# A change to a kernel

A Trainium2 kernel in raw Bass. Each change is traced through the code before it is run; then its result is given, and at the end why.

## The inputs

From the reference program:

~~~python
D_MODEL = 2048
BATCH = 1
SEQ = 256
DEPTH = 1
ATTN_WIDTH = D_MODEL // 2
HEAD_DIM = 64
N_Q_HEADS = ATTN_WIDTH // HEAD_DIM
N_KV_HEADS = 2
GROUP = N_Q_HEADS // N_KV_HEADS
KV_WIDTH = N_KV_HEADS * HEAD_DIM
WINDOW = 128
BLOCK = 128
RNN_WIDTH = D_MODEL - ATTN_WIDTH
RNN_HEAD_DIM = 128
N_RNN_HEADS = RNN_WIDTH // RNN_HEAD_DIM
CHUNK = 64
MIX_WIDTH = ATTN_WIDTH + RNN_WIDTH
D_FF = 4 * D_MODEL
IN_WIDTH = ATTN_WIDTH + 2 * KV_WIDTH + 4 * RNN_WIDTH
SPLITS = tuple(int(s) for s in np.cumsum([ATTN_WIDTH, KV_WIDTH, KV_WIDTH,
                                           RNN_WIDTH, RNN_WIDTH, RNN_WIDTH]))
EPS = 1e-6
DEPTH_2 = 2
MIX = D_MODEL
D_MLA = MIX // 2
D_CONV = MIX - D_MLA
N_HEADS = 8
NOPE_DIM = 128
ROPE_DIM = 64
V_DIM = D_MLA // N_HEADS
QK_DIM = NOPE_DIM + ROPE_DIM
Q_LORA = 512
KV_LORA = 256
ROPE_THETA = 10000.0
Q_BLOCK = 128
CONV_K = 31
IN_COLS = Q_LORA + KV_LORA + ROPE_DIM + D_MLA + 2 * D_CONV + D_CONV
_drawn_inputs = setup_inputs
def setup_inputs(seed=0):
    out = dict(first_inputs(seed))
    for name, value in second_inputs(seed + 1).items():
        if name != "x":
            out[name + "_2"] = value
    return out
def setup_inputs(seed=0):
    import zlib
    import numpy as np
    out = dict(_drawn_inputs(seed))
    spreads = {}
    factors = {'rnn_lb_logits': 8.0,
     'ada_b_2': 4.919,
     'norm_g_2': 3.803,
     'q_lat_g_2': 8.0,
     'kv_lat_g_2': 8.0,
     'q_norm_g_2': 8.0,
     'k_norm_g_2': 8.0,
     'glu_b_2': 8.0,
     'dw_b_2': 8.0,
     'conv_ln_g_2': 5.493,
     'conv_ln_b_2': 8.0,
     'b_pw_2': 8.0}
    for name, (base, spread) in spreads.items():
        noise = np.random.default_rng([zlib.crc32(name.encode()), seed]).standard_normal(out[name].shape)
        drawn = base * np.exp(spread * noise) if base else spread * noise
        out[name] = __import__('jax').numpy.asarray(drawn.astype(out[name].dtype))
    for name, factor in factors.items():
        out[name] = (out[name] * factor).astype(out[name].dtype)
    return out
~~~

## The kernel

This version passes the check below. Parts that the changes do not touch are left out, as marked.

~~~python
from contextlib import ExitStack
import numpy as np
import concourse.bass as bass
from concourse import mybir
F32 = mybir.dt.float32
F32R = mybir.dt.float32r
U32 = mybir.dt.uint32
I32 = mybir.dt.int32
ACT = mybir.ActivationFunctionType
ALU = mybir.AluOpType
AX = mybir.AxisListType
EPS = 1e-6
# ... lines 13 to 15 left out
NHL = 4
LAG = 4
# ... lines 18 to 20 left out
def columns():
# ... lines 22 to 65 left out
        tt = np.array([b * 2 * m + m + i for b in range(64 // m) for i in range(m)])[None, :]
# ... lines 67 to 89 left out
        self.e, self.signals, self.passed = e, signals, {}
    def wait_ge(self, name, value):
        if self.passed.get(name, 0) < value:
            self.passed[name] = value
            self.e.wait_ge(self.signals[name], value)
def step(nk):
    return max(2, nk // 2)
class Course:
# ... lines 98 to 108 left out
    def start(self, strand):
        self.strands.append(strand)
        return strand
# ... lines 112 to 129 left out
    def begin(self, n):
        for j in range(n.first, n.first + n.count):
            _, _, nk, w, _ = self.halves[j]
# ... lines 133 to 153 left out
        self.first, self.count, self.k0, self.kts, self.width = first, count, k0, kts, width
        self.pair, self.taken, self.before, self.done = pair, taken, before, first + count
        self.staggered, self.onto = staggered, onto
def weight_course(t):
# ... lines 158 to 164 left out
    def weights(tensor, which, k0=0, k1=None, pair=None):
        nonlocal turn
        kts, widths = sizes[tensor]
        for g in which:
# ... lines 169 to 171 left out
            for k in range(k0, k1 or kts, 8 if tensor == "w_up" else 4):
                nk = 8 if tensor == "w_up" else min(4, kts - k)
# ... lines 174 to 212 left out
    group, first, stored, taken, before = {}, 0, 0, 0, {}
    for tensor, g, k0, k1, kts, w, pair in order:
        count = (k1 - k0) // (4 if tensor == "w_up" else 2)
        mark = None
        if k1 == kts:
# ... lines 218 to 221 left out
                mark = ("g_mul", 8 * int(tensor[7]) + 2 * g + 2)
# ... lines 223 to 228 left out
            elif tensor == "w_down" and g >= 6:
                mark = ("y_gain", 2 * g + 2)
            elif tensor == "w_up":
# ... lines 232 to 235 left out
        staggered = (tensor, g) in (("w_out", 3), ("w_down", 7)) or (tensor[:6] == "w_out2" and g == 3)
        n = Group(first, count, k0, kts, w, pair, mark, None if k0 else before.get(pair), staggered,
                  tensor == "w_down" and g >= 6)
        before[pair] = mark
        group[(tensor, g) if k1 == kts else (tensor, g, "half")] = n
        first += count
    return chunks, group
# ... lines 243 to 249 stand in the diff
    "rope_v rope_t up_low up_sum up_relu up_sq up_h up_l "
    "gc uz taps0 taps1 l_sq l_ss l_rms l_root l_mul l_h l_l "
    "q_rope_sq h_sq h_sum h_rope_sum h_ms h_root h_gain h_rot h_sin h_rope h_wide h_apply "
    "a_score a_in a_top a_exp a_add a_probs a_tp a_pt a_pv a_out o_h o_l "
    "n_sum n_part n_mean n_sub n_sq n_ss n_ms n_root n_scale n_silu p_h p_l pw g_mm g_col g_out g_row g_mul x2"
).split()
def tiles(nc, ctx):
    ncol, nconst = columns()[1], constant_places()[1]
# ... lines 258 to 260 left out
    sb(ctx, "X", [128, 2, 2048])
# ... lines 262 to 269 left out
    sb(ctx, "PK", [128, ncol])
    sb(ctx, "CN", [128, nconst])
    sb(ctx, "Y", [128, 2, 2048])
# ... lines 273 to 279 left out
    for i in range(8):
        m[f"PS{i}"] = ctx.enter_context(nc.psum_tensor(f"PS{i}", [128, 512], F32))
# ... lines 282 to 284 left out
        sb(c, "FR", [128, 8, 256])
# ... lines 286 to 288 left out
        sb(c, "VA", [128, 2, 128])
        sb(c, "SINK", [128, 16])
        sb(c, "S", [128, 8, 384])
# ... lines 292 to 294 left out
        sb(c, "LB", [128, 2, 8])
# ... lines 296 to 324 left out
                sb(f, "GT", [128, 2048])
# ... lines 326 to 342 left out
def views(m):
    col, place = columns()[0], constant_places()[0]
    def pk(name):
# ... lines 346 to 356 left out
PAIRS = (0, 4, 1, 5, 2, 6, 3, 7)
TURNED_BY = ((2, 4, 6, 8), (3, 4, 6, 8), (3, 4, 6, 8), (3, 4, 6, 8))
V4 = "p (h c t) -> p h c t"
def tensor_program(e, m, signals, plan):
    chunks, group = plan
    pe = Queue(e, signals)
    pk, cn = views(m)
    ident, ones = cn("ident"), cn("ones")
    bank = [m[f"PS{i}"] for i in range(8)]
    free = {}
    HTh, HTl, Y, VT = m["HTh"], m["HTl"], m["Y"], m["VT"]
# ... lines 368 to 371 left out
    course = Course(chunks, split, adaptive)
    def small():
        b = course.small_bank()
        if b in free:
            pe.wait_ge(*free[b])
        return b
    def mm(b, c0, c1, lhs, rhs, st, sp, rows=slice(0, 128)):
        return e.matmul(bank[b][rows, c0:c1], lhs, rhs, start=st, stop=sp, skip_group_check=True)
    def row_products(bk, cols, rows, tt, ah, al, wh, wl, at, first, final):
# ... lines 381 to 402 stand in the diff
            pe.wait_ge("split", j + 1)
            for kk in range(nk):
                pe.wait_ge(*ready(2 * (j - n.first) + kk))
            op = tile(j, nk, 0)
# ... lines 407 to 412 stand in the diff
            free[2 * n.pair] = free[2 * n.pair + 1] = n.taken
    def products(n, act_h, act_l, ready, cols=None, rows=None, early=None):
        if n.before:
            pe.wait_ge(*n.before)
        if n.pair >= 2 and n.k0 == 0 and not n.onto:
            for b in (2 * n.pair, 2 * n.pair + 1):
                pe.wait_ge(*free[b])
        bk = [bank[2 * n.pair], bank[2 * n.pair + 1]]
        kt = n.k0
        for j, nk in course.begin(n):
            wh, wl, w = m[f"WH{j % NHL}"], m[f"WL{j % NHL}"], n.width
            pe.wait_ge("split", j + 1)
            for kk in range(nk):
                first, final = kt == 0 and not n.onto, kt == n.kts - 1
                ah, al = act_h(kt), act_l(kt)
                if early and j == n.first:
# ... lines 429 to 434 left out
                    pe.wait_ge(*ready(kt))
# ... lines 436 to 441 left out
                pe.wait_ge(*ready(kt))
# ... lines 443 to 455 left out
    def spread_sum(b, of, ready=None):
        for i in range(8):
            if ready:
                pe.wait_ge(*ready(i))
# ... lines 460 to 462 left out
    def joint_products(n, ready, turning):
        if n.before:
            pe.wait_ge(*n.before)
        bk = [bank[2 * n.pair], bank[2 * n.pair + 1]]
        kt = 0
        for j, nk in course.begin(n):
            wh, wl = m[f"WH{j % NHL}"], m[f"WL{j % NHL}"]
            pe.wait_ge("split", j + 1)
            for kk in range(nk):
                if turning and j == n.first and kk == 2:
                    course.beat()
                pe.wait_ge(*ready(kt))
# ... lines 475 to 482 left out
    def keep_warm(n):
        b = 4 + (course.turn + 1) % 4
        pe.wait_ge(*free[b])
# ... lines 486 to 490 left out
    def turn(q):
        for kt in range(16):
            b = small()
            pe.wait_ge("id", 16)
            pe.wait_ge("xs", 8 * q + TURNED_BY[q][kt // 4])
            for tt in range(2):
                op = e.transpose(bank[b][:, 128 * tt:128 * tt + 128], Y[:, tt, 128 * kt:128 * kt + 128], ident)
            op.then_inc(signals["turned"], 1)
            free[b] = ("ht_l", 16 * q + kt + 1) if q < 2 else ("ht_v", 16 * (q - 2) + kt + 1)
            if kt % (4 if q == 1 else 2) == (3 if q == 1 else 1):
                yield
    def h_ready(q):
        return lambda kt: ("ht_l", 16 * q + kt + 1)
    def h_early(q):
        return lambda kt: ("ht_h", 16 + kt + 1) if q < 2 else ("ht_v", 16 * (q - 2) + kt + 1)
    flags = set()
    def attention():
        QA, KA, VA, S = m["QA"], m["KA"], m["VA"], m["S"]
        PT = Y[:, 0, 0:1536].rearrange("p (a b) -> p a b", a=4)
# ... lines 510 to 516 stand in the diff
                        pair.append(small())
                    pe.wait_ge(*group["w_in", 2].taken)
                    pe.wait_ge(*group["w_in", g].taken)
                    for lo, b in zip((0, 64), pair):
                        mm(b, 0, 128, QA[lo:lo + 64, j, 0:128], KA[lo:lo + 64, 0:128], True, False)
                    for k, (lo, b) in enumerate(zip((0, 64), pair)):
                        mm(b, 128, 384, QA[lo:lo + 64, j, 128:256], KA[lo:lo + 64, :], False, True).then_inc(
                            signals["score"], 1)
                        free[b] = ("score_in", 8 * g + n + k + 1)
                if n == 9 and g == 0:
                    b = small()
                    for v in range(2):
# ... lines 529 to 552 stand in the diff
        pe.wait_ge("cn", 16)
        pe.wait_ge("att_sq", 1)
        spread_sum(b, lambda i: S[:, i, 0:256]).then_inc(signals["att_ss"], 1)
        free[b] = ("att_part", 1)
# ... lines 557 to 560 left out
        mm(b, 0, 256, ones, m["MXB"][:, :], True, True).then_inc(signals["att_ss"], 1)
        free[b] = ("att_root", 1)
        yield
        yield
    def recurrence():
        KK = m["KK"]
        for hh in range(2):
# ... lines 568 to 570 left out
            for n in range(20):
                if n == 4:
                    for half in range(2):
                        b = small()
                        pe.wait_ge("r_key", hh + 1)
                        pe.wait_ge(*group["w_in", 5 + hh].taken)
# ... lines 577 to 600 left out
    def head_outputs():
        HS, SR = m["HS"], m["S"][:, :, 0:256]
        VR = Y[:, 1, :].rearrange("p (t d) -> p t d", t=2)
        for hh in range(2):
            AD = flat(m["FR"][:, 4 * hh:4 * hh + 4, :]).rearrange("p (g t) -> p g t", g=8)
            for n in range(7):
                for i in range(2 * n, 2 * n + 2) if n < 2 else ():
# ... lines 608 to 612 left out
                    pe.wait_ge(*group["w_in", 7 + hh].taken)
                    mm(b, 0, 128, v0, AD[:, 2 * i, :], True, True)
                    mm(b, 128, 256, v0, m["AXX"][:, hh, i, :], False, False)
                    mm(b, 128, 256, v1, AD[:, 2 * i + 1, :], False, True).then_inc(signals["r_head"], 1)
# ... lines 617 to 715 left out
    def attend(L):
        QN, QP, KN, KP, V2, S2 = m["QN"], m["QP"], m["KN"], m["KP"], m["V2"], m["S2"]
        PT = flat(VT[:, :, :])[:, 0:768].rearrange("p (a b) -> p a b", a=2)
        while ("scores", L) not in flags:
            yield
        for n in range(26):
            if n % 2 == 0 and n < 16:
                h = n // 2
                lo = 64 * (h % 2)
# ... lines 725 to 777 left out
    def gate_rows(L):
# ... lines 779 to 782 left out
        e.transpose(bank[b][0:16, 0:128], m["MODC"][:, L, 2, :], ident).then_inc(signals["g_mm"], 1)
        free[b] = ("g_col", L + 1)
# ... lines 785 to 815 left out
    for cg in range(3):
# ... lines 817 to 823 left out
    for half in range(2):
        ready = lambda kt: ("up_l", 16 * half + kt // 2 + 1)
        for g in range(16):
            joint_products(group["w_up", 16 * half + g], h, half == 0 and g == 0)
        for cg in range(3 if half else 4):
# ... lines 829 to 831 left out
    for L in range(2):
# ... lines 833 to 861 left out
        for cg in range(2):
            products(group[f"w_out2_{L}", cg, "half"], *mla, rows=(0, 512))
# ... lines 864 to 866 left out
                     lambda kt: ("p_l", 8 * L + kt // 2 + 1), cols=4)
        both = (lambda kt: m["OH"][:, kt, :] if kt < 8 else HTh[:, kt - 8, :],
                lambda kt: m["OL"][:, kt, :] if kt < 8 else HTl[:, kt - 8, :],
# ... lines 870 to 876 stand in the diff
    chunks, group = plan
    dve = Queue(e, signals)
    pk, cn = views(m)
    ident = cn("ident")
    mask_words = cn("masks").bitcast(U32)
    bank = [m[f"PS{i}"] for i in range(8)]
    X, Y, ST, HTh, HTl, VT = m["X"], m["Y"], m["ST"], m["HTh"], m["HTl"], m["VT"]
    MODC, HS, MXB = m["MODC"], m["HS"], m["MXB"]
    col = columns()[0]
    def tt(name, out, a, b, op):
        return e.tensor_tensor(out, a, b, op).then_inc(signals[name], 1)
    def split(j, i, k0, nk, w, final):
        dve.wait_ge("high", j + 1)
        e.tensor_tensor(m[f"WL{j % NHL}"][:, 0:nk * w], m[f"RAW{i % NRAW}"][:, k0 * w:(k0 + nk) * w],
                        m[f"WH{j % NHL}"][:, 0:nk * w].bitcast(F32), ALU.subtract).then_inc(signals["split"], 1)
    def adaptive(i):
# ... lines 893 to 899 left out
        if k == 15:
            a = col[f"ada_b{layer}"][0] + 16 * third
            dve.wait_ge("pk", 16)
            dve.wait_ge("ada", n)
            tt("ada_col", mod, mod, m["PK"][:, a:a + 16], ALU.add)
    course = Course(chunks, split, adaptive)
# ... lines 906 to 908 left out
    def row_sum(slot, width, first, count, *before):
        dve.wait_ge(*before)
        rows[0] += 1
        e.tensor_reduce(ST[:, slot:slot + width], ST[:, first:first + width * count]
                        .rearrange("p (t c) -> p t c", t=width), AX.X, ALU.add).then_inc(signals["mean"], 1)
    def row_rstd(slot, width=1):
        rows[1] += 1
        s = ST[:, slot:slot + width]
        dve.wait_ge("root", rows[1])
        e.reciprocal(s, s).then_inc(signals["rstd"], 1)
        dve.wait_ge("rstd", rows[1])
    def scaled(t, *cs):
        for c in cs:
            e.tensor_scalar(Y[:, t, 512 * c:512 * c + 512], X[:, t, 512 * c:512 * c + 512], ST[:, 54 + t:55 + t], None,
                            ALU.mult).then_inc(signals["xs"], 1)
    def turn(q):
        gain = pk(("mix_pre", "mlp_pre")[q]) if q < 2 else None
        for kt in range(16):
            b = small()
            if q < 2:
                dve.wait_ge("ht_h", 16 * q + kt + 1)
                e.scalar_tensor_tensor(HTl[:, kt, :], b[:, 0:256], gain[:, kt:kt + 1], HTh[:, kt, :].bitcast(F32),
                                       ALU.mult, ALU.subtract).then_inc(signals["ht_l"], 1)
            else:
                dve.wait_ge("ht_v", 16 * (q - 2) + kt + 1)
                tt("ht_l", HTl[:, kt, :], VT[:, kt % 4, :], HTh[:, kt, :].bitcast(F32), ALU.subtract)
# ... lines 935 to 937 left out
    def attention():
        S, MX, SM = m["S"], m["MX"], m["SM"]
        RB, OA = MXB, m["QA"]
        def pairs(v):
            return v.rearrange("p (k j) -> p k j", k=2)
        for g in range(2):
# ... lines 944 to 950 stand in the diff
                    dve.wait_ge("cn", 16)
                    dve.wait_ge("score", 8 * g + n)
                    if g:
# ... lines 954 to 958 left out
                if n == 8:
# ... lines 960 to 962 left out
                    e.tensor_reduce(MX[:, 0, :], S[:, :, PARTS[0]], AX.X, ALU.max).then_inc(signals["top"], 1)
                if n == 9:
                    e.tensor_reduce(MX[:, 1, :], S[:, :, PARTS[1]], AX.X, ALU.max).then_inc(signals["top"], 1)
# ... lines 966 to 976 left out
                if n in (12, 14):
# ... lines 978 to 985 left out
                    for h in (2 * half, 2 * half + 4):
                        for i in range(2):
                            op = e.tensor_tensor(S[:, h:h + 2, PARTS[i]], S[:, h:h + 2, PARTS[i]],
                                                 SM[:, i, h:h + 2].rearrange("p (h o) -> p h o", o=1)
                                                 .broadcast_to([128, 2, PARTS[i].stop - PARTS[i].start]), ALU.mult)
# ... lines 991 to 999 stand in the diff
        course.small_bank()
        yield
        yield
# ... lines 1003 to 1008 left out
        for i in range(8):
            if i == 4:
                yield
            e.scalar_tensor_tensor(OA[:, i, :], OA[:, i, :], pk("attn_gain")[:, i:i + 1], RB[:, :], ALU.mult,
                                   ALU.mult).then_inc(signals["att_out"], 1)
    def forget_bounds():
        dve.wait_ge("pk", 16)
        tt("lb", m["LB"][:, 1, :], pk("lb0"), pk("lb1"), ALU.subtract)
    def recurrence():
# ... lines 1018 to 1039 left out
        for hh in range(2):
# ... lines 1041 to 1047 left out
            for n in range(20):
                if n == 1:
                    dve.wait_ge("r_f", hh + 1)
# ... lines 1051 to 1258 left out
    def heads(L):
        KV, HS, SQR, COS, SIN = m["KV"], m["HS"], m["SQR"], m["COS"], m["SIN"]
        for u, rope, turns in ((2 * L, 1, 1), (2 * L + 1, 4, 5)):
# ... lines 1262 to 1267 left out
            turned = []
# ... lines 1269 to 1385 left out
        cols = slice(512 * cg, 512 * cg + 512)
        tt("y_sum", Y[:, i, cols], bank[2 * n.pair + i][:, :], Y[:, i, cols], ALU.add)
    def gained(r, n, cg, i):
        cols = slice(512 * cg, 512 * cg + 512)
# ... lines 1390 to 1401 left out
            e.scalar_tensor_tensor(x, y, ST[:, 42 + i:43 + i], x, ALU.mult, ALU.add).then_inc(signals["x_up"], 1)
# ... lines 1403 to 1464 left out
    for cg in range(3):
# ... lines 1466 to 1493 left out
    for half in range(2):
# ... lines 1495 to 1501 left out
        for cg in range(4):
# ... lines 1503 to 1508 left out
            for i in range(2) if half and cg < 3 else ():
                if i == 0 and cg < 2:
                    dve.wait_ge("half_done", n.done)
# ... lines 1512 to 1515 left out
    for L in range(2):
# ... lines 1517 to 1526 left out
        dve.wait_ge("x_sq", 8 * L + 20)
        e.memset(m["UV"][:, :, 0:30], 0.0).then_inc(signals["uz"], 1)
        def glued(g, c0):
            n = group[f"w_in2_{L}", g]
            for j, _ in course.begin(n):
                if j < n.done - 1:
                    continue
                dve.wait_ge("half_done", n.done)
                dve.wait_ge("uz", L + 1)
                dve.wait_ge(*group[f"w_in2_{L}", g + 1].taken)
# ... lines 1537 to 1541 left out
                op.then_inc(signals["taken"], 1)
# ... lines 1543 to 1564 left out
        for cg in range(2):
# ... lines 1566 to 1568 left out
        for g in range(2):
            n = group[f"w_pw_{L}", g]
            course.group(n)
            dve.wait_ge("half_done", n.done)
            dve.wait_ge(*group[f"w_in2_{L}", 9].taken)
            for f in range(4):
                op = e.scalar_tensor_tensor(CG[:, 4 * g + f, :],
                                            bank[2 * n.pair + f // 2][:, 256 * (f % 2):256 * (f % 2) + 256],
                                            pk(f"b_pw{L}")[:, 4 * g + f:4 * g + f + 1], CG[:, 4 * g + f, :], ALU.add,
                                            ALU.mult)
            op.then_inc(signals["taken"], 1)
# ... lines 1580 to 1582 left out
        for cg in range(4):
            n = group[f"w_out2_{L}", cg]
            cols = slice(512 * cg, 512 * cg + 512)
            if cg == 3 and L == 0:
                gates(1)
            course.group(n)
            dve.wait_ge("g_row", 16 * L + 16)
# ... lines 1590 to 1595 stand in the diff
                    continue
                for t in range(2) if cg < 3 else (i,):
                    tt("g_mul", Y[:, t, cols], bank[2 * n.pair + t][:, :], m["GT"][:, cols], ALU.mult)
                for t in range(2) if cg < 3 else (i,):
                    dve.wait_ge("g_mul", 8 * L + 2 * cg + t + 1)
                    tt("x2", X[:, t, cols], X[:, t, cols], Y[:, t, cols], ALU.add)
                if cg == 3 and L == 0:
                    if i == 0:
                        course.cut_ahead(1)
                    else:
                        scaled(0, 0, 1)
                    row_sum(54 + i, 1, 44 + 4 * i, 4, "x_sq", 20 + 7 + i)
# ... lines 1608 to 1613 stand in the diff
    pk, cn = views(m)
    bank = [m[f"PS{i}"] for i in range(8)]
    X, Y, ST, HTh, HTl, VT = m["X"], m["Y"], m["ST"], m["HTh"], m["HTl"], m["VT"]
    MODC, HS, MXB = m["MODC"], m["HS"], m["MXB"]
    def split(j, i, k0, nk, w, final):
        act.wait_ge(f"raw{i % NRAW}", 16 * (i // NRAW + 1))
        if j >= NHL:
            act.wait_ge("half_done", j - NHL + 1)
        e.activation(m[f"WH{j % NHL}"][:, 0:nk * w], m[f"RAW{i % NRAW}"][:, k0 * w:(k0 + nk) * w],
# ... lines 1623 to 1625 left out
    course = Course(chunks, split, adaptive)
# ... lines 1627 to 1629 left out
    EPS_COL, EPS_HEADS = ST[:, 61:62], ST[:, 60:61]
    def row_root(slot, width=1):
        rows[0] += 1
        act.wait_ge("mean", rows[0])
        e.activation(ST[:, slot:slot + width], ST[:, slot:slot + width], ACT.Sqrt, scale=1.0 / 2048.0,
                     bias=EPS_COL).then_inc(signals["root"], 1)
    def root_table():
        e.activation(ST[:, 63:64], ST[:, 62:63], ACT.Sqrt)
    def turn(q):
        L = q - 2
        if q < 2:
            act.wait_ge("pk", 16)
# ... lines 1642 to 1645 left out
        for kt in range(16):
            b = small()
            act.wait_ge("turned", 16 * q + kt + 1)
            if q < 2:
                e.activation(HTh[:, kt, :], b[:, 0:256], ACT.Copy, scale=gain[:, kt:kt + 1]).then_inc(
                    signals["ht_h"], 1)
            else:
                e.activation(HTh[:, kt, :], b[:, 0:256], ACT.Identity, scale=ST[:, kt:kt + 1],
                             bias=MODC[:, L, 0, kt:kt + 1])
                if kt >= 4:
                    act.wait_ge("ht_l", 16 * q + kt - 3)
                e.activation(VT[:, kt % 4, :], b[:, 0:256], ACT.Identity, scale=ST[:, kt:kt + 1],
                             bias=MODC[:, L, 0, kt:kt + 1]).then_inc(signals["ht_v"], 1)
# ... lines 1659 to 1661 left out
    def attention():
        S, MX, SM, OA = m["S"], m["MX"], m["SM"], m["QA"]
        PT = Y[:, 0, 0:1536].rearrange("p (a b) -> p a b", a=4)
# ... lines 1665 to 1671 stand in the diff
                for h in (n - 10, n - 6) if 10 <= n < 14 else ():
                    act.wait_ge("top_neg", g + 1)
                    for i in range(2):
                        op = e.activation(S[:, h, PARTS[i]], S[:, h, PARTS[i]], ACT.Exp, bias=MX[:, 2 + i, h:h + 1],
                                          accum_out=SM[:, i, h:h + 1])
                if n == 11:
                    act.wait_ge("soft_sink", 2 * g + 2)
# ... lines 1679 to 1690 stand in the diff
                    e.activation(PT[:, k % 4, :], turned[:, 0:384], ACT.Copy).then_inc(signals["pt"], 1)
                if n == 10 and g == 0:
                    act.wait_ge("va_mm", 1)
                    e.activation(m["VA"][:, :, :], values[:, 0:256].rearrange("p (t d) -> p t d", t=2),
# ... lines 1695 to 1703 stand in the diff
        act.wait_ge("pt_mm", 16)
        e.activation(S[:, :, 0:256], OA[:, :, :], ACT.Square).then_inc(signals["att_sq"], 1)
        yield
# ... lines 1707 to 1714 left out
        e.activation(MXB[:, :], b[:, 0:256], ACT.Sqrt, scale=1.0 / (32 * 1024.0), bias=EPS_COL).then_inc(
            signals["att_root"], 1)
        yield
    def recurrence():
# ... lines 1719 to 1721 left out
        for hh in range(2):
# ... lines 1723 to 1725 left out
            for n in range(20):
                if n == 1:
                    act.wait_ge("r_f", hh + 1)
# ... lines 1729 to 1762 left out
    def head_outputs():
        HS, SR = m["HS"], m["S"][:, :, 0:256]
        for hh in range(2):
            OR = m["FR"][:, 4 * hh:4 * hh + 4, :]
            for n in range(7):
# ... lines 1768 to 1778 left out
                if n == 4:
                    act.wait_ge("r_ss", hh + 1)
                    act.wait_ge("r_wide", 2 * hh)
                    e.activation(HS[0:64, :], b[0:64, 0:256], ACT.Sqrt, scale=1.0 / 128.0, bias=EPS_COL[0:64, :]).then_inc(
# ... lines 1783 to 1812 left out
    def convolution(L, c0):
        UV, UG = m["UV"], m["UG"]
        dw = pk(f"dw_w{L}").rearrange("p (c j) -> p c j", j=31)
        for turn_ in course.tap_steps(L, c0):
            for c in range(c0, c0 + 4) if turn_[0] == 0 else ():
                act.wait_ge(*group[f"w_in2_{L}", c0].taken)
                e.activation(UG[:, c, :], UV[:, c, 0:256], ACT.Identity, scale=dw[:, c, 0:1],
                             bias=pk(f"dw_b{L}")[:, c:c + 1]).then_inc(signals[f"taps{c0 // 4}"], 1)
# ... lines 1821 to 1856 left out
    def heads(L):
        QP, KV, HS, SQR = m["QP"], m["KV"], m["HS"], m["SQR"]
        for u, rope in ((2 * L, 1), (2 * L + 1, 4)):
            while u % 2 and ("queries", L) not in flags:
                yield
            for n in range(11):
# ... lines 1863 to 1881 left out
                if n == 5:
# ... lines 1883 to 1886 left out
                    e.activation(HS[:, :], bank[at][:, 0:256], ACT.Sqrt, scale=1.0 if u % 2 else 1.0 / 192.0,
                                 bias=EPS_HEADS if u % 2 else EPS_COL).then_inc(signals["h_root"], 1)
# ... lines 1889 to 1894 left out
    def attend(L):
        S2, MX, SM = m["S2"], m["MX2"], m["SM2"]
        MG = Y[:, 0, :].rearrange("p (h t) -> p h t", h=8)
        PT = flat(VT[:, :, :])[:, 0:768].rearrange("p (a b) -> p a b", a=2)
        while ("scores", L) not in flags:
            yield
        for n in range(26):
# ... lines 1902 to 1913 left out
            if n % 2 and 3 <= n < 19:
                h = (n - 3) // 2
                act.wait_ge("a_top", 16 * L + 2 * h + 2)
                for i in range(2):
                    op = e.activation(S2[:, h, PARTS[i]], S2[:, h, PARTS[i]], ACT.Exp, scale=-1.0,
                                      bias=MX[:, i, h:h + 1], accum_out=SM[:, i, h:h + 1])
# ... lines 1920 to 1928 left out
            if n % 2 == 0 and 6 <= n < 22:
                turned = small()
# ... lines 1931 to 1933 left out
    def channel_norm(L, taps):
# ... lines 1935 to 1937 left out
        for n in range(15):
# ... lines 1939 to 1952 left out
            if n == 9:
                act.wait_ge("n_ss", 2 * L + 2)
                e.activation(MXB[:, :], b[:, 0:256], ACT.Sqrt, scale=1.0 / (32 * 1024.0), bias=EPS_COL).then_inc(
                    signals["n_root"], 1)
            for f in (2 * n - 20,) if 10 <= n < 14 else ():
                act.wait_ge("n_scale", 4 * L + f // 2 + 1)
                for i in (f, f + 1):
                    op = e.activation(UG[:, i, :], UG[:, i, :], ACT.Silu, scale=pk(f"ln_g{L}")[:, i:i + 1],
                                      bias=pk(f"ln_b{L}")[:, i:i + 1])
                op.then_inc(signals["n_silu"], 1)
                act.wait_ge("n_silu", 4 * L + f // 2 + 1)
                act.wait_ge("half_done", group[f"w_in2_{L}", 9].done)
# ... lines 1965 to 1976 left out
    def store_T(n, dst, func=ACT.Copy, scale=1.0):
        act.wait_ge("half_done", n.done)
# ... lines 1979 to 1982 left out
    def store_R(n, dst):
        act.wait_ge("half_done", n.done)
# ... lines 1985 to 1987 left out
    def store_biased(n, dst, func, bias):
        act.wait_ge("half_done", n.done)
        for f in range(4):
            op = e.activation(dst(f), bank[2 * n.pair + f // 2][:, 256 * (f % 2):256 * (f % 2) + 256], func,
                              bias=bias[:, f:f + 1])
        op.then_inc(signals["stored"], 1)
    def square_sum(src, junk, r, cg, i):
        if r or cg or i:
            act.wait_ge("y_sq", 8 * r + 2 * cg + i)
        e.activation(junk, src, ACT.Square, accum_out=ST[:, 32 + 4 * i + cg:33 + 4 * i + cg]).then_inc(
            signals["y_sq"], 1)
    def row_square(r, i, c):
        at = slice(512 * c, 512 * c + 512)
        act.wait_ge("x_up", 8 * r + 4 * i + c + 1)
        e.activation(Y[:, i, at], X[:, i, at], ACT.Square,
                     accum_out=ST[:, 44 + 4 * i + c:45 + 4 * i + c]).then_inc(signals["x_sq"], 1)
# ... lines 2004 to 2009 left out
    def second_rows(r, n, junk):
        square_sum(bank[2 * n.pair + 1][:, :], junk, r, 3, 1)
# ... lines 2012 to 2017 left out
        row_square(r, 1, 2)
        row_square(r, 1, 3)
        row_root(55)
# ... lines 2021 to 2027 stand in the diff
        at = slice(1024 * c, 1024 * c + 1024)
        act.wait_ge(name, 16)
        e.activation(Y[:, 1, at], X[:, 1, at], ACT.Square, accum_out=ST[:, 46 + c:47 + c]).then_inc(signals["x_sq"], 1)
# ... lines 2031 to 2037 left out
    QA, KA, FR, QR = m["QA"], m["KA"], m["FR"], m["QR"]
    VR = Y[:, 1, :].rearrange("p (t d) -> p t d", t=2)
    GR = Y[:, 0, :].rearrange("p (h t) -> p h t", h=8)
    n = group["w_in", 2]
    course.group(n)
    act.wait_ge("half_done", n.done)
    e.activation(KA[:, :], bank[2 * n.pair][:, 0:256], ACT.Copy)
    e.activation(MXB[:, :], bank[2 * n.pair][:, 256:512], ACT.Copy).then_inc(signals["stored"], 1)
    def queries(g):
# ... lines 2047 to 2052 stand in the diff
        if g == 0:
            act.wait_ge("lb", 1)
            e.activation(LB[:, 0, :], LB[:, 1, :], ACT.Sigmoid).then_inc(signals["lb_sig"], 1)
            act.wait_ge("lb_sig", 1)
# ... lines 2057 to 2067 stand in the diff
    queries(0)
    side_a = course.start(attention())
    projections(0)
# ... lines 2071 to 2073 left out
    for g in range(2):
        course.group(group["w_in", 7 + g])
        store_R(group["w_in", 7 + g], lambda i: VR[:, i, 512 * g:512 * g + 512])
    side_h = course.start(head_outputs())
    side_m = course.start(attention_half())
    for g in range(2):
        course.group(group["w_in", 9 + g])
# ... lines 2081 to 2084 left out
    act.wait_ge("half_done", group["w_in", 10].done)
    for i in (0, 4):
        act.wait_ge("r_done", i // 4 + 1)
        e.activation(HTh[:, 8 + i:12 + i, :], FR[:, i:i + 4, :], ACT.Copy).then_inc(signals["mix_h"], 1)
    act.wait_ge("r_wide", 4)
    e.dma_start(HS[:, :].bitcast(I32), t["positions"].broadcast_to([128, 256])).then_inc(signals["pos"], 16)
    act.wait_ge("mix_l", 4)
    e.dma_start(m["GB1"][:, :], t["mix_post"].broadcast_to([128, 2048])).then_inc(signals["gain"], 16)
    course.start(modulation())
    for cg in range(4):
# ... lines 2095 to 2098 left out
        for i in range(2):
            if cg == 3 and i == 0:
                act.wait_ge("tile0", 1)
            else:
                act.wait_ge("half_done", n.done)
# ... lines 2104 to 2114 left out
    def hidden_parts(j, half, g):
# ... lines 2116 to 2123 left out
        if half:
            act.wait_ge("half_done", group["w_down", 3].done)
        e.activation(flat(m["Uh"][:, 2 * g:2 * g + 2, :]), u, ACT.Copy).then_inc(signals["up_h"], 1)
    def post_gain(cg):
        cols = slice(512 * cg, 512 * cg + 512)
        act.wait_ge("up_l", 32)
        act.wait_ge("y_gain", 8 + 2 * cg)
        e.dma_start(UR[1], t["mlp_post"][:, cols].broadcast_to([128, 512])).then_inc(signals["gain"], 16)
    for half in range(2):
        for g in range(16):
# ... lines 2134 to 2139 left out
            act.wait_ge("half_done", n.done)
            act.wait_ge("up_l", max(16 * half + g - 1, 0))
            for i in range(2):
                e.activation(UR[g % 2][:, 256 * i:256 * i + 256], bank[2 * n.pair + i][:, 256:512], ACT.Copy).then_inc(
                    signals["up_low"], 1)
        for cg in range(4):
            n = group["w_down", 4 * half + cg]
            cols = slice(512 * cg, 512 * cg + 512)
            if half:
# ... lines 2149 to 2157 left out
                for i in range(2) if cg < 3 else ():
                    if cg < 2:
                        act.wait_ge("y_sum", 2 * cg + i + 1)
# ... lines 2161 to 2170 left out
    act.wait_ge("tile0", 2)
    first_rows(1, n, UR[0])
    act.wait_ge("half_done", n.done)
# ... lines 2174 to 2176 left out
    for L in range(2):
# ... lines 2178 to 2194 left out
        act.wait_ge("half_done", n.done)
        e.activation(flat(KV[:, 0:2, :]), bank[2 * n.pair][:, :], ACT.Copy)
        e.activation(KV[:, 2, :], bank[2 * n.pair + 1][:, 0:256], ACT.Copy).then_inc(signals["stored"], 1)
# ... lines 2198 to 2230 left out
        for cg in range(2):
            course.group(group[f"w_out2_{L}", cg, "half"])
        course.drain(side, norm)
        for g in range(2):
            course.group(group[f"w_pw_{L}", g])
            for i in range(4 * g, 4 * g + 4, 2):
                act.wait_ge(*group[f"w_pw_{L}", g].taken)
                e.activation(HTh[:, i:2 + i, :], CG[:, i:i + 2, :], ACT.Copy).then_inc(signals["p_h"], 1)
        for cg in range(4):
# ... lines 2240 to 2243 left out
            for i in range(2) if L == 0 else ():
                if cg == 3 and i == 0:
                    course.cut_ahead(1)
                act.wait_ge("x2", 2 * cg + i + 1)
                e.activation(Y[:, i, cols], X[:, i, cols], ACT.Square,
                             accum_out=ST[:, 44 + 4 * i + cg:45 + 4 * i + cg]).then_inc(signals["x_sq"], 1)
                if cg == 3:
                    row_root(54 + i)
def sync_program(e, m, signals, plan, t):
    chunks, group = plan
    sp = Queue(e, signals)
    nconst = constant_places()[1]
    halves, adaptive, emptied = 0, 0, []
    for kind, _, nk, *_ in chunks:
        if kind == "w":
            halves += nk // step(nk)
            emptied.append(("split", halves))
        else:
            adaptive += 1
            emptied.append(("ada", adaptive))
# ... lines 2264 to 2282 stand in the diff
def program(nc, t):
    with ExitStack() as ctx:
        m = tiles(nc, ctx)
        signals = {name: ctx.enter_context(nc.semaphore(name)) for name in SIGNALS}
# ... lines 2287 to 2311 left out
        cols = w[:, c:c + n] if order is None else w[:, order[c:c + n]]
# ... lines 2313 to 2315 left out
def kernel(**inputs):
# ... lines 2317 to 2347 left out
    pk = np.zeros((128, ncol), np.float32)
# ... lines 2349 to 2390 left out
~~~

## The check

Each version is built for the chip and then run in the instruction-level simulator with its race detector on. The run must end, and the outputs must be finite and agree with the reference within bounds. A version can fail by a data race, a semaphore race, a deadlock, NaN or inf, wrong values, a read of memory that it has not written, or a refusal by the build. The simulator fills memory that was never written with NaN and refuses most reads of bytes that still belong to an earlier tile.

## Change 1, to the kernel above

~~~diff
--- before.py
+++ after.py
@@ -243,7 +243,7 @@
 SIGNALS = (
     "raw0 raw1 raw2 raw3 x0 x0b x1 x1b pk id cn c sink gain pos out "
     "high split half_done stored taken ada ada_col c_act "
-    "warm mean root rstd xs turned ht_v ht_h ht_l x_sq x_up mix_h mix_l tile0 y_sum y_sq y_gain "
+    "warm mean root rstd xs turned ht_v ht_h ht_l x_sq x_up mix_h mix_l tile0 tile1 y_sum y_sq y_gain "
     "va_mm va score score_in top top_neg soft_exp soft_sink soft_add probs pt_mm pt pv oa att_sq att_part att_ss att_ms att_root att_out "
     "ones_row lb lb_sig r_f r_log r_key r_cum r_last r_att r_diag r_gap r_exp0 r_edge r_cross r_ax "
     "r_diff r_exp r_pair r_level r_head r_out r_sq r_ss r_ms r_root r_wide r_unit r_done "
@@ -381,22 +381,22 @@
         c, width = rows
         sh, sl = ah[:, 128 * tt:128 * tt + 128], al[:, 128 * tt:128 * tt + 128]
         mh, ml = wh[:, at + c:at + c + width], wl[:, at + c:at + c + width]
-        out = bk[1][:, width * tt:width * tt + width] if cols else bk[tt][:, 0:width]
+        out = bk[1][:, width * tt:width * tt + width] if cols else bk[tt][:, c:c + width]
         st = first and not (cols and tt)
         e.matmul(out, sh, mh, start=st, stop=False, skip_group_check=True)
         e.matmul(out, sh, ml, start=False, stop=False, skip_group_check=True)
         return e.matmul(out, sl, mh, start=False, stop=final, skip_group_check=True)
-    def staggered(n, act_h, act_l, ready):
+    def staggered(n, act_h, act_l, ready, last=False):
         if n.before:
             pe.wait_ge(*n.before)
         if n.pair >= 2 and not n.onto:
             for b in (2 * n.pair, 2 * n.pair + 1):
                 pe.wait_ge(*free[b])
         bk = [bank[2 * n.pair], bank[2 * n.pair + 1]]
-        def tile(j, nk, tt):
+        def tile(j, nk, tt, columns=(0, n.width)):
             for kk in range(nk):
                 kt = 2 * (j - n.first) + kk
-                op = row_products(bk, None, (0, n.width), tt, act_h(kt), act_l(kt), m[f"WH{j % NHL}"],
+                op = row_products(bk, None, columns, tt, act_h(kt), act_l(kt), m[f"WH{j % NHL}"],
                                   m[f"WL{j % NHL}"], kk * n.width, kt == 0 and not n.onto, kt == n.kts - 1)
             return op
         for j, nk in course.begin(n):
@@ -407,6 +407,12 @@
             if j < n.done - LAG:
                 tile(j, nk, 1).then_inc(signals["half_done"], 1)
         op.then_inc(signals["tile0"], 1)
+        if last:
+            for c in (0, 256):
+                for j in range(n.done - LAG, n.done):
+                    op = tile(j, 2, 1, (c, 256))
+                op.then_inc(signals["tile1"], 1)
+            return
         for j in range(n.done - LAG, n.done):
             tile(j, 2, 1).then_inc(signals["half_done"], 1)
         if n.pair >= 2:
@@ -510,7 +516,7 @@
         for g in range(2):
             while ("query", g) not in flags:
                 yield
-            for n in range(24):
+            for n in range(25):
                 if n < 8 and n % 2 == 0:
                     j, pair = 4 * g + n // 2, []
                     for _ in range(2):
@@ -529,24 +535,24 @@
                         op = e.transpose(bank[b][:, 128 * v:128 * v + 128], m["MXB"][:, 128 * v:128 * v + 128], ident)
                     op.then_inc(signals["va_mm"], 1)
                     free[b] = ("va", 1)
-                if 13 <= n < 21:
-                    h = PAIRS[n - 13]
+                if 14 <= n < 22:
+                    h = PAIRS[n - 14]
                     b = small()
-                    pe.wait_ge("probs", 4 * g + (n - 13) // 4 * 2 + h // 4 + 1)
+                    pe.wait_ge("probs", 4 * g + (n - 14) // 4 * 2 + h // 4 + 1)
                     for c in range(3):
                         op = e.transpose(bank[b][:, 128 * c:128 * c + 128], S[:, h, 128 * c:128 * c + 128], ident)
                     op.then_inc(signals["pt_mm"], 1)
-                    free[b] = ("pt", 8 * g + n - 12)
-                if 16 <= n < 24 and n % 2 == 0:
+                    free[b] = ("pt", 8 * g + n - 13)
+                if 17 <= n < 25 and n % 2:
                     b = small()
-                    pe.wait_ge("pt", 8 * g + n - 14)
+                    pe.wait_ge("pt", 8 * g + n - 15)
                     pe.wait_ge("va", 1)
                     for c0, keys, v in ((0, slice(0, 256), 0), (128, slice(256, 384), 1)):
                         for k, lo in enumerate((0, 64)):
-                            op = mm(b, c0, 256, VA[:, v, lo:lo + 64], PT[:, (n - 16 + k) % 4, keys], v == 0, v == 1,
+                            op = mm(b, c0, 256, VA[:, v, lo:lo + 64], PT[:, (n - 17 + k) % 4, keys], v == 0, v == 1,
                                     slice(lo, lo + 64))
                     op.then_inc(signals["pv"], 1)
-                    free[b] = ("oa", 4 * g + (n - 16) // 2 + 1)
+                    free[b] = ("oa", 4 * g + (n - 17) // 2 + 1)
                 yield
         yield
         b = small()
@@ -870,7 +876,7 @@
                 lambda kt: ("o_l", 4 * L + kt // 2 + 1) if kt < 8 else ("p_l", 8 * L + kt // 2 + 1))
         for cg in range(3):
             products(group[f"w_out2_{L}", cg], *both, rows=(0, 512))
-        staggered(group[f"w_out2_{L}", 3], *both)
+        staggered(group[f"w_out2_{L}", 3], *both, last=L == 1)
         if L == 0:
             keep_warm(12)
 def vector_program(e, m, signals, plan):
@@ -944,7 +950,7 @@
             while ("query", g) not in flags:
                 yield
             sink = pairs(m["SINK"][:, :])[:, :, 4 * g:4 * g + 4]
-            for n in range(24):
+            for n in range(25):
                 if 1 <= n <= 8:
                     i = PAIRS[n - 1]
                     slope = float(np.exp2(np.float32(-8.0 * (4 * g + i % 4 + 8 * (i // 4) + 1) / 16)))
@@ -991,9 +997,9 @@
                         op.then_inc(signals["probs"], 1)
                 if n == 9 and g == 0:
                     course.small_bank()
-                if 13 <= n < 21:
+                if 14 <= n < 22:
                     course.small_bank()
-                if 16 <= n < 24 and n % 2 == 0:
+                if 17 <= n < 25 and n % 2:
                     course.small_bank()
                 yield
         yield
@@ -1590,6 +1596,8 @@
             for i in range(2):
                 if cg == 3 and i == 0:
                     dve.wait_ge("tile0", 3 + L)
+                elif cg == 3 and L:
+                    continue
                 else:
                     dve.wait_ge("half_done", n.done)
                 if cg < 3 and i:
@@ -1608,6 +1616,12 @@
                     row_rstd(54 + i)
         if L == 0:
             scaled(1, 0, 1)
+    for k in range(2):
+        cols = slice(1536 + 256 * k, 1792 + 256 * k)
+        dve.wait_ge("tile1", k + 1)
+        tt("g_mul", Y[:, 1, cols], bank[2 * n.pair + 1][:, 256 * k:256 * k + 256], m["GT"][:, cols], ALU.mult)
+        dve.wait_ge("g_mul", 16 + k)
+        tt("x2", X[:, 1, cols], X[:, 1, cols], Y[:, 1, cols], ALU.add)
 def scalar_program(e, m, signals, plan, t):
     chunks, group = plan
     act = Queue(e, signals)
@@ -1665,7 +1679,7 @@
         for g in range(2):
             while ("query", g) not in flags:
                 yield
-            for n in range(24):
+            for n in range(25):
                 if n < 8 and n % 2 == 0:
                     course.small_bank()
                     course.small_bank()
@@ -1679,12 +1693,12 @@
                     e.activation(MX[:, 0:2, :], MX[:, 0:2, :], ACT.Exp).then_inc(signals["soft_exp"], 1)
                 if n == 13:
                     op.then_inc(signals["soft_exp"], 1)
-                if 17 <= n < 25 and n % 2:
-                    j = 4 * g + (n - 17) // 2
+                if 18 <= n < 26 and n % 2 == 0:
+                    j = 4 * g + (n - 18) // 2
                     act.wait_ge("pv", j + 1)
                     e.activation(OA[:, j, :], sums[:, 0:256], ACT.Copy).then_inc(signals["oa"], 1)
-                if 14 <= n < 22:
-                    k = n - 14
+                if 15 <= n < 23:
+                    k = n - 15
                     act.wait_ge("pt_mm", 8 * g + k + 1)
                     if 8 * g + k >= 4:
                         act.wait_ge("pv", 4 * g + k // 2 - 1)
@@ -1695,9 +1709,9 @@
                                  ACT.Copy).then_inc(signals["va"], 1)
                 if n == 9 and g == 0:
                     values = small()
-                if 13 <= n < 21:
+                if 14 <= n < 22:
                     turned = small()
-                if 16 <= n < 24 and n % 2 == 0:
+                if 17 <= n < 25 and n % 2:
                     sums = small()
                 yield
         act.wait_ge("oa", 8)
@@ -2021,7 +2035,6 @@
     e.dma_start(X[:, 1, 0:1024], t["x"][0, 128:256, 0:1024]).then_inc(signals["x1"], 16)
     e.dma_start(X[:, 1, 1024:2048], t["x"][0, 128:256, 1024:2048]).then_inc(signals["x1b"], 16)
     e.dma_start(m["CN"][:, 0:128], t["cn"][:, 0:128]).then_inc(signals["id"], 16)
-    e.dma_start(m["PK"][:, :], t["pk"]).then_inc(signals["pk"], 16)
     act.wait_ge("warm", 3)
     root_table()
     for c, name in enumerate(("x1", "x1b")):
@@ -2047,6 +2060,15 @@
         course.group(group["w_in", g])
         store_T(group["w_in", g], QA[:, 4 * g:4 * g + 4, :], scale=0.125)
         flags.add(("query", g))
+    def forget(g):
+        LB = m["LB"]
+        act.wait_ge("lb_sig", 2)
+        act.wait_ge(*group["w_in", 3 + g].taken)
+        for i in range(4 * g, 4 * g + 4):
+            op = e.activation(FR[:, i, :], FR[:, i, :], ACT.Identity, scale=LB[:, 1, i:i + 1], bias=LB[:, 0, i:i + 1])
+            if i % 4 == 3:
+                op.then_inc(signals["r_f"], 1)
+            yield
     def projections(g):
         LB = m["LB"]
         course.group(group["w_in", 3 + g])
@@ -2057,11 +2079,7 @@
             e.activation(LB[:, 1, :], LB[:, 0, :], ACT.Identity, scale=-1.0, bias=ST[:, 62:63]).then_inc(
                 signals["lb_sig"], 1)
         store_T(group["w_in", 3 + g], FR[:, 4 * g:4 * g + 4, :], ACT.Sigmoid)
-        act.wait_ge("lb_sig", 2)
-        act.wait_ge(*group["w_in", 3 + g].taken)
-        for i in range(4 * g, 4 * g + 4):
-            op = e.activation(FR[:, i, :], FR[:, i, :], ACT.Identity, scale=LB[:, 1, i:i + 1], bias=LB[:, 0, i:i + 1])
-        op.then_inc(signals["r_f"], 1)
+        course.start(forget(g))
         course.group(group["w_in", 5 + g])
         store_T(group["w_in", 5 + g], QR[:, 4 * g:4 * g + 4, :], ACT.Silu)
         flags.add(("proj", g))
@@ -2264,19 +2282,22 @@
     e.dma_start(m["X"][:, 0, 0:1024], t["x"][0, 0:128, 0:1024]).then_inc(signals["x0"], 16)
     e.dma_start(m["X"][:, 0, 1024:2048], t["x"][0, 0:128, 1024:2048]).then_inc(signals["x0b"], 16)
     for i, (_, src, nk, w, *_) in enumerate(chunks):
+        if i == 0:
+            sp.wait_ge("x0", 16)
         if i == 1:
+            e.dma_start(m["PK"][:, :], t["pk"]).then_inc(signals["pk"], 16)
             sp.wait_ge("x0b", 16)
         if i == NRAW:
             e.dma_start(m["CN"][:, 128:nconst], t["cn"][:, 128:nconst]).then_inc(signals["cn"], 16)
         if i >= NRAW:
             sp.wait_ge(*emptied[i - NRAW])
         e.dma_start(m[f"RAW{i % NRAW}"][:, 0:nk * w], src).then_inc(signals[f"raw{i % NRAW}"], 16)
-    for cg in range(4):
-        for i in range(2):
-            cols = slice(512 * cg, 512 * cg + 512)
-            sp.wait_ge("x2", 8 + 2 * cg + i + 1)
-            e.dma_start(t["out"][0, 128 * i:128 * i + 128, cols], m["X"][:, i, cols]).then_inc(signals["out"], 16)
-    sp.wait_ge("out", 8 * 16)
+    pieces = [(i, slice(512 * cg, 512 * cg + 512)) for cg in range(4) for i in range(2)]
+    pieces[-1:] = [(1, slice(1536, 1792)), (1, slice(1792, 2048))]
+    for k, (i, cols) in enumerate(pieces):
+        sp.wait_ge("x2", 8 + k + 1)
+        e.dma_start(t["out"][0, 128 * i:128 * i + 128, cols], m["X"][:, i, cols]).then_inc(signals["out"], 16)
+    sp.wait_ge("out", 16 * len(pieces))
     for i in range(NRAW):
         sp.wait_ge(f"raw{i}", 16 * len(range(i, len(chunks), NRAW)))
 ROPE_STEPS = 17
~~~

### Trace

1. The hunks, in order.
- SIGNALS: adds `tile1`.
- `row_products`: the row output becomes `bk[tt][:, c:c + width]`.
- `staggered`: gains `last`; the final LAG halves of tile 1 run as two 256-column passes, each raising `tile1` instead of `half_done`.
- PE `attention`: 25 steps, transposes at n 14..21, PV at odd n 17..23; call with `last=L == 1`.
- DVE `attention`: 25 steps, `small_bank` turns shifted alike.
- DVE tail: skips cg 3, i 1 at L 1; new loop on `tile1`, bank `2 * n.pair + 1`, `g_mul`, `x2`.
- ACT `attention`: 25 steps, `oa` at even n 18.., `pt` at n 15..22.
- ACT: the PK load is removed; the FR affine moves into the strand `forget(g)`.
- Sync: waits `x0`, issues PK, stores 9 pieces.

2. `row_products`. `staggered` passed `(0, n.width)` and the printed `products` calls pass `rows=(0, 512)`, so c = 0 and the slice is unchanged. Other callers are left out. With (256, 256) the weights `wh[:, at + c:at + c + width]` line up with output columns 256:512. The last four halves j = done−4..done−1 map to four distinct slots with NHL = 4, and no later half exists to overwrite them, so both passes read the right weights.

3. Accumulation in the `last` passes. `both` covers kt 0..15, so count = 16 // 2 = 8 halves. Tile 1 runs full width for the first four (kt 0..7), and `st` is true only at kt == 0. The passes cover kt 8..15 with start False. The Trainium skill (PSUM — Partial Sum Buffer) states that a matmul without `first_mm` adds where the written-bit is set, and that `last_mm` has no effect. The kt 0 matmul set the bits on all 512 columns, so the sums are right in both halves.

4. Attention shift, PE against ACT. PE transposes at n = 14..21 raise `pt_mm` to 8g+1..8g+8, with `free[b] = ("pt", 8g + n − 13)` giving 8g+1 at n = 14 and 8g+8 at n = 21. ACT at n = 15 has k = 0 and waits for `pt_mm` 8g+1 on the `turned` bank taken at n = 14; at n = 22, k = 7. PV at n = 17 waits for `pt` 8g+2 and reads slots 0, 1; n = 19 waits for 8g+4, slots 2, 3; n = 23 waits for 8g+8, slots (6+k) % 4 = 2, 3. ACT `oa` runs at n = 18, 20, 22, 24, with j = 4g..4g+3, and n = 24 lies inside `range(25)`. All three engines take small banks at the same n in the same order (transposes, then sums). The `probs` wait at n = 14, 15, 18, 21 gives 4g+1, +2, +3, +4, as before. The shift is consistent.

5. PK on the sync queue. It keeps its own semaphore, and `adaptive`, `forget_bounds` and ACT `turn` wait `pk` 16. Is any ACT reader left relying on queue order? None could have, since issuing a DMA never signalled completion. The wait on `x0` is met by the DMA issued just above it.

6. `forget(g)`. The waits on `lb_sig` 2 and on `w_in` 3+g `taken` move along with the writes, and `r_f` rises once per g on the last activation. DVE and ACT both wait `r_f` hh+1 at n == 1. Could ACT's own `recurrence` wait be queued ahead of the increment? `forget` starts before `("proj", g)` is flagged and needs four beats. How `Course` advances strands is left out, so this is not decided by the printed lines.

7. Counts in the tail. At L = 1, `g_mul` stands at 8 + 6 = 14 after cg 0..2, and at 15 after cg 3, i 0 (wait 8+6+0+1 = 15). The new loop raises it to 16 and 17 and waits 16 + k: matched. `x2` is 15 after i 0, then 16 and 17. Sync pieces k = 0..6 wait 9..15, and k = 7, 8 wait 16, 17 for columns 1536:1792 and 1792:2048. `out` ends at 9 × 16 = 144. `n` is the group of L 1, cg 3, left over from the loop, and GT is covered by `g_row` 32.

8. Lost `half_done` increments. The `return` drops four increments, so `half_done` ends at n.done − 4. ACT `split` waits j − 3, at most n.done − 4 for j = done − 1, which the first four halves supply. The DVE wait for n.done at cg 3, i 1 is skipped by `elif cg == 3 and L: continue`. ACT lines 2240 to 2243 are left out; the printed body there runs only for L == 0. No printed wait is stranded.

9. The new PSUM read. PE order: pass c = 0 writes `bk[1][:, 0:256]` in 4 × 2 × 3 = 24 matmuls, and the last raises `tile1` to 1. Pass c = 256 then writes `bk[1][:, 256:512]` in 24 more, with no PE wait before them, and raises `tile1` to 2. DVE at k = 0 runs `dve.wait_ge("tile1", 1)` and then reads `bank[2 * n.pair + 1][:, 0:256]`. That is the same tensor as `bk[1]`: [128, 512] fp32, 2048 bytes per partition, one bank. The read covers bytes 0..1023 and the second pass writes bytes 1024..2047, both on all 128 partitions, so all four quadrants are shared.

Does anything keep the read apart from the second pass? DVE waits only for `tile1` 1. PE does not wait on `g_mul` 16, and DVE does not wait for `tile1` 2 until k = 1. The Trainium skill (PSUM — Partial Sum Buffer) states that a TensorE write and a VectorE read on one bank × quadrant collide even on disjoint columns, and that the guard must go by bank and not by address. The earlier split between `tile0` and tile 1 used two banks, `bk[0]` and `bk[1]`; this split puts both halves in one. The read at k = 0 and 24 matmuls into the same bank are therefore unordered.

The read at k = 1 follows `tile1` 2, raised on the last matmul, and is clean. The i = 0 read of `bk[0]` after `tile0` 4 meets no later write to that bank.

10. Weighing. Steps 2 to 5, 7 and 8 close on printed lines. Step 6 leaves a possible deadlock that depends on unseen strand code and would come earlier in the run, but nothing printed shows it. Step 9 is a missing order that holds on every schedule: no semaphore links the DVE read of columns 0:256 with the PE writes to columns 256:512 of bank `2 * n.pair + 1`. The forecast is a PSUM bank conflict at the end of the kernel, reported as a data race; a pass would need the detector to compare PSUM by bytes rather than by bank.

Verdict before the run: it fails with a data race (chance of passing: 12 in 100).

### Result

The version failed with a data race.

~~~text
PsumBankConflict: PSUM bank conflict (core 0): DVE READ(PS7) and the earlier PE WRITE(PS7) both use PSUM bank 7, partitions 0-31, and nothing orders them: the earlier instruction is PE instruction #11914 and engine DVE is only synchronized with PE instructions through #11895.
Prior Instruction I-13133 :  PE Matmult out=[dt.float32@PS7_set+256:[[512, 128], [1, 256]]] in=[dt.float32r@WH3_set+256:[[1024, 128], [1, 256]], dt.float32r@HT_set+3200:[[8192, 128], [1, 128]]] start_tensor_calc=False stop_tensor_calc=False tile_size=(128, 128) tile_position=(0, 0) 
Current Instruction I-16892 : DVE TensorTensor wait:S[tile1]>=1 out=[dt.float32@Y_set+3584:[[4096, 128], [1, 256]]] in=[dt.float32@PS7_set:[[512, 128], [1, 256]], dt.float32@GT_set+1536:[[2048, 128], [1, 256]]] op=AluOpType.mult  update:S[g_mul]++1
~~~

## Trying a fix

Step 9 already found this fault. PE #11914 is a Matmult of the second pass, writing `PS7_set+256`; DVE I-16892, held only by `S[tile1]>=1`, reads `PS7_set` for `g_mul`. DVE is synchronized with PE only through #11895, so bank 7 is shared without order.

~~~diff
--- before.py
+++ after.py
@@ -394,8 +394,15 @@
                 pe.wait_ge(*free[b])
         bk = [bank[2 * n.pair], bank[2 * n.pair + 1]]
+        if last:
+            home = group["w_out2_1", 0].pair
+            spare = [bk[0], bank[2 * home]]
+            for cg in range(3):
+                if group["w_out2_1", cg].pair == home:
+                    pe.wait_ge("g_mul", 10 + 2 * cg)
         def tile(j, nk, tt, columns=(0, n.width)):
             for kk in range(nk):
                 kt = 2 * (j - n.first) + kk
-                op = row_products(bk, None, columns, tt, act_h(kt), act_l(kt), m[f"WH{j % NHL}"],
+                to = spare if columns[0] else bk
+                op = row_products(to, None, columns, tt, act_h(kt), act_l(kt), m[f"WH{j % NHL}"],
                                   m[f"WL{j % NHL}"], kk * n.width, kt == 0 and not n.onto, kt == n.kts - 1)
             return op
@@ -406,5 +413,7 @@
             op = tile(j, nk, 0)
             if j < n.done - LAG:
-                tile(j, nk, 1).then_inc(signals["half_done"], 1)
+                for columns in ((0, 256), (256, 256)) if last else ((0, n.width),):
+                    second = tile(j, nk, 1, columns)
+                second.then_inc(signals["half_done"], 1)
         op.then_inc(signals["tile0"], 1)
         if last:
@@ -1620,5 +1629,6 @@
         cols = slice(1536 + 256 * k, 1792 + 256 * k)
         dve.wait_ge("tile1", k + 1)
-        tt("g_mul", Y[:, 1, cols], bank[2 * n.pair + 1][:, 256 * k:256 * k + 256], m["GT"][:, cols], ALU.mult)
+        b = 2 * group["w_out2_1", 0].pair if k else 2 * n.pair + 1
+        tt("g_mul", Y[:, 1, cols], bank[b][:, 256 * k:256 * k + 256], m["GT"][:, cols], ALU.mult)
         dve.wait_ge("g_mul", 16 + k)
         tt("x2", X[:, 1, cols], X[:, 1, cols], Y[:, 1, cols], ALU.add)
~~~

Columns 256:512 of tile 1 now accumulate from kt 0 in a bank of group `w_out2_1`, 0, with their own start, so the `tile1` 1 read of bank 7 meets no later write there. The `g_mul` wait orders the DVE reads of the reused bank first, and `half_done` counts stay. The risk is the left-out pair assignment: that group likely sits in pair 0 or 1, but sharing pair 3 would bring tile 0's bank into play. A pass is likely. Chance of passing: 85 in 100.

The patched version passed the check.

The run confirms that nothing in the simulator objects once columns 256:512 of tile 1 have their own bank; the patched version was not run on a chip. The patch cures the fault and keeps both `tile1` reads. The `g_mul` wait stands before tile 0, which does not use the reused bank. That the pair of `w_out2_1`, 0 was suitable was a guess at left-out lines; no run tested the wait alone.

## Why change 1 failed

The deciding rule is in the Trainium skill (PSUM — Partial Sum Buffer): two engines on one bank × quadrant collide even on disjoint columns, so the guard goes by bank. Before the change, DVE read tile 1's bank only after `dve.wait_ge("half_done", n.done)`, whose last increment sits on the final matmul into it; the early read after `tile0` used the other bank.

A chip would be harmed too (not run): by that page an overlap raises `PSUM_COLLISION` and colliding reads mostly return wrong data.

The trace in hindsight. The forecast was right, and step 9 decided it. The counts of step 7 (`g_mul` and `x2` 15, 16, 17; `out` 144) recount correctly, and they hold in the patched version too. Step 6 rested on left-out `Course` code; the failing run itself got past both `r_f` waits to the `tile1` read at the end of the kernel, so that doubt is settled in the simulator. Steps 2, 5 and 8 also leaned on left-out callers and waits, and the patched version passed with those parts of the change in place. Step 10 therefore said too much when it had steps 2 and 8 close on printed lines: both steps themselves name lines that are left out. The message settles step 10's doubt: between two engines the detector compares PSUM by bank and partitions, not by bytes.

To carry over. When a matmul output is split into column pieces so that another engine can start reading early, check that the piece being read and the piece still being written lie in different PSUM banks or quadrants. Otherwise a wait must order the two: either the reader waits for the last matmul into that bank and quadrant, or the next matmul into it waits for the read.
